# A change to a kernel

A Trainium2 kernel in Tile. Each change is traced through the code before it is run; then its result is given, and at the end why.

## The inputs

From the reference program:

~~~python
D_MODEL = 1024
BATCH = 1
SEQ = 512
DEPTH = 2
N_MIXERS = 4
RMS_EPS = 1e-6
LN_EPS = 1e-5
NEG_INF = -1e30
BIG = 1e9
D_FF = -(-8 * D_MODEL // (3 * 256)) * 256
CONV_WIDTH = 31
NSA_HEAD_DIM = 64
NSA_HEADS = D_MODEL // NSA_HEAD_DIM
NSA_KV_GROUPS = 4
NSA_CMP_BLOCK = 32
NSA_CMP_STRIDE = 16
NSA_SLC_BLOCK = 64
NSA_TOP_N = 16
NSA_LOCAL_BLOCKS = 2
NSA_WINDOW = 512
NSA_Q_CHUNK = 32
NSA_PROJ = NSA_HEADS * NSA_HEAD_DIM + 6 * NSA_KV_GROUPS * NSA_HEAD_DIM + 3 * NSA_HEADS
ROPE_THETA = 500000.0
ROPE_DIMS = NSA_HEAD_DIM // 4
S5_GROUP = 16
S5_STATE = 64
S5_N_GROUPS = D_MODEL // S5_GROUP
POOL_WINDOWS = (2, 4, 8, 16)
POOL_GROUP = D_MODEL // len(POOL_WINDOWS)
kernel_name = 'hybrid_conv_nsa_s5_pool_trunk'
~~~

The reference program's inputs, by name, type and shape:

~~~text
x: float32 [1, 512, 1024]
positions: int32 [512]
norm_mix: float32 [2, 1024]
norm_ffn: float32 [2, 1024]
ffn_w_in: float32 [2, 1024, 5632]
ffn_w_out: float32 [2, 2816, 1024]
conv_w_in: float32 [1, 1024, 2048]
conv_b_in: float32 [1, 2048]
conv_w_dw: float32 [1, 31, 1024]
conv_b_dw: float32 [1, 1024]
conv_ln_g: float32 [1, 1024]
conv_ln_b: float32 [1, 1024]
conv_w_out: float32 [1, 1024, 1024]
nsa_w_in: float32 [1, 1024, 2608]
nsa_q_gain: float32 [1, 64]
nsa_k_gain: float32 [1, 3, 64]
nsa_cmp_pos: float32 [1, 2, 32, 64]
nsa_cmp_w1: float32 [1, 2, 2048, 64]
nsa_cmp_b1: float32 [1, 2, 64]
nsa_cmp_w2: float32 [1, 2, 64, 64]
nsa_w_out: float32 [1, 1024, 1024]
s5_lam_re: float32 [0, 64, 64]
s5_lam_im: float32 [0, 64, 64]
s5_log_step: float32 [0, 64]
s5_b_re: float32 [0, 64, 64, 16]
s5_b_im: float32 [0, 64, 64, 16]
s5_c_re: float32 [0, 64, 16, 64]
s5_c_im: float32 [0, 64, 16, 64]
s5_d: float32 [0, 1024]
s5_w_glu: float32 [0, 1024, 2048]
s5_b_glu: float32 [0, 2048]
pool_w: float32 [0, 4, 256, 256]
pool_scale: float32 [0, 1024]
~~~

## The kernel

This version passes the check below. Parts that the changes do not touch are left out, as marked.

~~~python
import math
from contextlib import ExitStack
import numpy as np
import concourse.bass as bass
import concourse.tile as tile
from concourse import mybir
from concourse._compat import with_exitstack
F32 = mybir.dt.float32
F32R = mybir.dt.float32r
BF16 = mybir.dt.bfloat16
I32 = mybir.dt.int32
AF = mybir.ActivationFunctionType
ALU = mybir.AluOpType
AX = mybir.AxisListType
PSUM = bass.MemoryType.PSUM
P = 128
T = 512
D = 1024
NK = 8
# ... lines 20 to 24 left out
NEG = -1e30
# ... lines 26 to 31 left out
V_QG, V_KG, V_CB = 72, 73, 76
V_INVF, V_SGN, V_ISR, V_NISR = 78, 79, 80, 81
NVEC = 82
C_ID = 0
# ... lines 36 to 43 stand in the diff
NNSA = N_E + 768
DVE_CONV = (0, 1)
PE_CONV = (2, 3, 4, 5, 6, 7)
LN_ORDER = (0, 1)
# ... lines 48 to 53 left out
PH_B = 48
NPH = PH_B + 8 * len(PE_CONV)
# ... lines 56 to 62 left out
BESIDE = {
    2: {"b": "vc w"},
    3: {"b": "w r0 r1"},
    4: {"b": "w r2", 3: "m1 h1"},
    5: {"b": "w i1 f0 r3", 6: "y0 e0"},
# ... lines 68 to 87 stand in the diff
NST = NF - NREG
NB = 7
EARLY = 3
SROWS = tuple(range(3, 11))
# ... lines 92 to 95 left out
ROW_SLOT = {f: ("gah", "gal", "S2", "gbh", "gbl")[i % 5] for i, f in enumerate(RROWS[3:13])}
ROW_AT = {1: (21, 11), **{j: (RROWS[j + 2],) for j in range(2, 11)}}
RAW_AT = {2: 0, 4: 1, 6: 2, 8: 3}
SUM_AT = {3: 0, 5: 1, 7: 2, 9: 3}
FINISHED = 2
TABLES_AT = {8: 0, 9: 1, 10: 2, 11: 3, 12: 4}
# ... lines 102 to 108 stand in the diff
ASIDE = 32
BEFORE_SW = 24
SKEW = 4
def _two_pi_pieces():
    rest, out = 2.0 * math.pi, []
    for _ in range(4):
# ... lines 115 to 117 left out
        out.append(piece)
        rest -= piece
    out.append(float(np.float32(rest)))
    return out
class Ordered:
    def __init__(self, tc, eng, on):
        self.tc, self.eng, self.on = tc, eng, on
    def __getattr__(self, name):
        f = getattr(self.eng, name)
# ... lines 127 to 134 left out
def strands(z, n=T):
    return z.rearrange("p (c a b) -> p c b a", a=2, b=n // 2) if n < z.shape[1] else z.rearrange("p (a b) -> p b a", a=2)
def stored(z, n=T):
    return z.rearrange("p (c a b) -> p c a b", a=2, b=n // 2) if n < z.shape[1] else z.rearrange("p (a b) -> p a b", a=2)
def source(z, n=T):
    return z.rearrange("p (c b a) -> p c a b", a=2, b=n // 2) if n < z.shape[1] else z.rearrange("p (b a) -> p a b", a=2)
@with_exitstack
def trunk(ctx: ExitStack, tc: tile.TileContext, A, out):
    order = [False]
    nc = Engines(tc, order)
    cst = ctx.enter_context(tc.tile_pool(name="cst", bufs=1))
    ctx.enter_context(tc.tile_pool(name="edge", bufs=1, side="right")).tile([P, EDGE], F32, name="edge")
    xp = ctx.enter_context(tc.tile_pool(name="xp", bufs=1))
    wp = ctx.enter_context(tc.tile_pool(name="wp", bufs=3))
    tp = ctx.enter_context(tc.tile_pool(name="tp", bufs=2))
    hx = [ExitStack()]
    hps = [hx[0].enter_context(tc.tile_pool(name="hp", bufs=1, reuse_waits="tile"))]
    cnt = [0]
    def nm(s):
        cnt[0] += 1
        return f"{s}_{cnt[0]}"
# ... lines 156 to 192 left out
    raws, split, los = {}, {}, set()
# ... lines 194 to 205 left out
    def w_dma(i, eng=None):
        if i in raws or i >= len(units):
            return
        ap, cols, _ = units[i]
        t = wp.tile([P, 1024], F32, tag="wr", name=f"wr{i}")
        (eng or nc.sync).dma_start(t[:, :cols], ap)
        raws[i] = t
    def w_hi(i):
# ... lines 214 to 216 left out
        _, cols, c0 = units[i]
        hi = wp.tile([P, 1024], F32R, tag="wh", name=f"wh{i}", bufs=2)[:, c0:]
        lo = wp.tile([P, 1024], F32R, tag="wl", name=f"wl{i}", bufs=2)[:, c0:]
        parted(after(nc.scalar.activation(hi[:, :cols], raws[i][:, :cols], AF.Copy), pin.get(AF)))
        split[i] = (hi, lo)
    def w_lo(i=None):
# ... lines 223 to 226 left out
        hi, lo = split[i]
# ... lines 228 to 251 left out
    cb = cx0.enter_context(tc.tile_pool(name="cb", bufs=1, side="right"))
    ph = cb.tile([P, NPH], F32, name="ph")
# ... lines 254 to 256 left out
    cc = cst.tile([P, NCST], F32, name="cc")
# ... lines 258 to 260 left out
    ident = cc[:, C_ID:C_ID + 128]
# ... lines 262 to 271 left out
        held(nc.tensor.matmul(ps, wh, xh, start=first, stop=False))
        held(nc.tensor.matmul(ps, wh, xl, start=False, stop=False))
        held(nc.tensor.matmul(ps, wl, xh, start=False, stop=last))
# ... lines 275 to 286 left out
    def warm(ps, n, behind=None):
        for _ in range(n):
# ... lines 289 to 296 left out
        held(nc.scalar.activation(put(hh[m]), take(x[m]), AF.Copy, scale=g))
        held(nc.vector.scalar_tensor_tensor(put(hl[m]), take(x[m]), g, put(hh[m]), ALU.mult, ALU.subtract))
    def sum_x(m, acc, eng=None, on_v=False):
# ... lines 300 to 306 left out
    def finish_x(m, gcol, acc, eng=None):
# ... lines 308 to 315 left out
        ps = pool.tile([P, T], F32, tag=tag, name=nm("ssq"))
# ... lines 317 to 359 left out
        ps = pool.tile([P, T], F32, tag=tag, name=nm("pp"))
# ... lines 361 to 369 left out
    def conv_module():
        acc = new_acc()
        with ExitStack() as cx:
            cp = cx.enter_context(tc.tile_pool(name="cp", bufs=1, side="right"))
# ... lines 374 to 399 left out
            def first_w():
                cols = units[0][1]
                state["next"] = 1
                hi, lo = split[0]
# ... lines 404 to 410 left out
            hi, lo = (wp.tile([P, 1024], F32R, tag=t, name=f"{t}0", bufs=2) for t in ("wh", "wl"))
# ... lines 412 to 460 left out
                gr = ct.tile([P, T], F32, tag="A", bufs=3, name=f"gr{i}")
# ... lines 462 to 522 left out
            def conv_ev(i, ps, g0, n):
                ce, nb, _ = sh["g", i]
# ... lines 525 to 538 left out
            def ln_shift(i):
# ... lines 540 to 543 left out
                s2 = cp.tile([P, 8, 64], F32, tag="c", bufs=3, name="s2")[:16]
# ... lines 545 to 552 left out
                q = ct.tile([P, T], F32, tag="A", name=f"lsq{i}", bufs=3)
# ... lines 554 to 557 left out
                    sh["ps"] = pa.tile([P, T], F32, tag="pst", name="lnst", bufs=1)
                for e, z in enumerate((vch[LN_ORDER[n]], q)):
                    r0 = 64 * (n % 2) + 32 * e
                    pe(nc.tensor.matmul(sh["ps"][r0:r0 + 32], onesb[:, :32], z, start=n < 2, stop=n >= NLN - 2))
# ... lines 562 to 680 left out
            po = cx.enter_context(tc.tile_pool(name="po", bufs=6, space=PSUM, reuse_waits="tile"))
# ... lines 682 to 691 left out
                lny[i] = ct.tile([P, T], F32, tag="A", bufs=3, name=f"lny{i}")
# ... lines 693 to 726 left out
    def ffn(acc, gnext, layer, between=None):
        gcol = (V_NF0, V_NF1)[layer]
        H = T // 2
        def pe(ins):
            return ins if order[0] else tc.keep_in_program_order(ins)
        with ExitStack() as cx:
            fp = cx.enter_context(tc.tile_pool(name="fp", bufs=1, side="right", reuse_waits="tile"))
            ft = cx.enter_context(tc.tile_pool(name="ft", bufs=1, side="right", reuse_waits="tile"))
            pm = cx.enter_context(tc.tile_pool(name="fpm", bufs=6, space=PSUM, reuse_waits="tile"))
            pa = cx.enter_context(tc.tile_pool(name="fpa", bufs=2, space=PSUM, reuse_waits="tile"))
# ... lines 737 to 740 left out
            sw = sx.enter_context(tc.tile_pool(name="sw", bufs=1, side="right", reuse_waits="tile"))
# ... lines 742 to 756 left out
            ah, al, ys = {}, {}, {}
# ... lines 758 to 762 left out
            def new_y(f):
                k = f - EARLY - 1
                if f < EARLY or k >= 2 * NK:
                    ys[f] = tp.tile([P, T], F32, tag="sq", name=nm("y"))
                elif k < 0:
                    ys[f] = fp.tile([P, T], F32, tag=f"y{f}", name=nm("y"))
                else:
                    ys[f] = hps[0].tile([P, T], F32, tag=f"h{'hl'[k // NK]}{k % NK}", name=nm("y"))
# ... lines 771 to 786 left out
            def operand_z(c):
# ... lines 788 to 791 left out
                h_, l_ = (ball[:, SKEW + (2 * c + i) * NB * H:SKEW + (2 * c + i + 1) * NB * H] for i in range(2))
# ... lines 793 to 818 left out
            S, S2, raw, part = {}, {}, {}, {}
# ... lines 820 to 825 left out
            def s_pre(n):
                if n < NALL:
                    S[n] = sw.tile([P, 2 * T], F32, tag="S", bufs=3, name=nm("S"))
# ... lines 829 to 836 left out
                    t = S2[n] = sw.tile([P, 2 * T], F32, tag="S2", name=nm("S2"))
                    pe(eng.tensor_tensor(t[:, :T], S[n][:, :T], w[:, :T], ALU.add))
                    pe(eng.tensor_tensor(t[:, T:], t[:, :T], w[:, T:2 * T], ALU.add))
            def s_part(n, key, *of):
                h_ = sw.tile([P, len(of) * T], F32R, tag=key + "h", name=nm("sh"))
                l_ = sw.tile([P, len(of) * T], F32R, tag=key + "l", name=nm("sl"))
# ... lines 843 to 882 left out
            def pair(n, prev):
                q = dict(n=n, a=bank())
                last = n == NST - 1
                w1 = next_w(False)
# ... lines 887 to 899 left out
                c1 = copied(q["a"], "c1")
# ... lines 901 to 937 left out
            def in_turn(*fs):
                def run():
                    for f, *z in fs:
                        f(*z)
# ... lines 942 to 975 left out
            hps[0] = hx[0].enter_context(tc.tile_pool(name="hp", bufs=1, reuse_waits="tile"))
# ... lines 977 to 979 left out
            rh, rw, pss = {}, {}, {}
# ... lines 981 to 990 left out
            def block(c, d, e, neg=False):
                h_, l_, e = stored(bh[c][:, d], H), stored(bl[c][:, d], H), source(e, H)
                if neg:
                    pe(nc.scalar.activation(h_, e, AF.Copy, scale=-1.0))
                    pe(nc.vector.scalar_tensor_tensor(l_, e, -1.0, h_, ALU.mult, ALU.subtract))
                else:
                    pe(nc.scalar.activation(h_, e, AF.Copy))
                    pe(nc.vector.tensor_tensor(l_, e, h_, ALU.subtract))
# ... lines 999 to 1072 left out
            def out_pair(n, prev):
                m0 = 2 * (n - NST)
# ... lines 1075 to 1077 left out
                w1 = next_w(False)
# ... lines 1079 to 1132 left out
    def rope_tables():
# ... lines 1134 to 1155 left out
        def sines():
# ... lines 1157 to 1159 left out
            nc.scalar.activation(cosT, n, AF.Sin, bias=halfpi, scale=-1.0)
        def scaled():
            g.tensor_scalar(sinT, sinT, v(V_SGN), None, ALU.mult)
            g.tensor_scalar(cosT, cosT, v(V_ISR), v(V_NISR), ALU.mult, ALU.add)
        return cosT, sinT, (load, turns, rest, sines, scaled)
    def nsa(acc, cosT, sinT, gnext):
        cx = ExitStack()
# ... lines 1167 to 1180 stand in the diff
            nc.sync.dma_start(z[:, :256], A["cn"][:, N_VM:N_VM + 256])
            ez = [qk.tile([64, T], F32, tag=t, name=nm("cne"), bufs=b) for t, b in (("q2", Q2B), ("sc", 1))]
            for i in range(2):
# ... lines 1184 to 1190 stand in the diff
                nc.gpsimd.memset(e_[64:].bitcast(F32), 0.0)
# ... lines 1192 to 1203 stand in the diff
            return a
        def qk_rs(C, a, n):
            p = C["p"]
            pt = p2.tile([P, 4, n], F32, tag="p2", name=nm("qat"))
            for t in range(4):
                (nc.tensor.matmul(pt[:, t, :], a[:, t * P:(t + 1) * P], C["sel"][:, 64:64 + n], start=True, stop=True))
            y2 = p.tile([P, 4, 2, 32], F32, tag="qy2", name=nm("qy2"))
            nc.gpsimd.memset(y2, 0.0)
            def chain():
                b = p.tile([P, 4 * n], F32, tag="qb", name=nm("qb"))
                nc.vector.scalar_tensor_tensor(b.rearrange("p (t n) -> p t n", t=4),
                                               box["ms"].unsqueeze(2).to_broadcast([P, 4, n]), RMS_EPS, pt,
                                               ALU.mult, ALU.add)
                y = rsqrt(p, b, P, 4 * n, "qr")
                nc.vector.tensor_copy(y2[:, :, :, :n], y.rearrange("p (t n) -> p t n", t=4).unsqueeze(2)
                                      .to_broadcast([P, 4, 2, n]))
# ... lines 1220 to 1239 stand in the diff
        qx = ExitStack()
        qk = pool(qx, "qk", 1, side="right", reuse_waits="tile")
        sx = ExitStack()
        kp = pool(sx, "kp", 1, side="right", reuse_waits="tile")
        w1 = {}
        def load_w1(c):
            t = ap_.tile([P, 2, 8, DH], F32, tag="w1v", name=f"w1_{c}", bufs=2)
            nc.sync.dma_start(t, A["cw1"][c])
            w1[c] = t
        kr = [qk.tile([P, 16, 2, 32], F32, tag="S", name=f"kr{c}", bufs=3) for c in range(2)]
        kb = {}
        C = consts(kp)
        w2 = kp.tile([P, 2, DH], F32, name="w2")
        def loads():
            for c in (1, 0):
                load_w1(c)
                for par in range(2):
                    nc.gpsimd.dma_start(w2[par * 64:par * 64 + 64, c], A["cw2"][c])
        ks, oT = [], []
        box = {}
# ... lines 1260 to 1279 left out
            sqs[e] = (qk.tile([P, T], F32, tag="q2", name=nm("qsq"), bufs=Q2B) if e in (4, 5) else
                      kp.tile([P, T], F32, tag="qsq", name=nm("qsq"), bufs=SQB))
# ... lines 1282 to 1285 left out
        def nsa_hooks():
            def late(m, *sums):
# ... lines 1288 to 1293 left out
            hs = {}
# ... lines 1295 to 1305 left out
        nc.gpsimd.tensor_copy(box["ms"], msq[0])
# ... lines 1307 to 1309 left out
            kb[c] = qk.tile([P, 8, 2, 66], F32, tag="S", name=f"kb{c}", bufs=3)
# ... lines 1311 to 1320 left out
        def behind(f):
            if box.get("steps"):
                later.append(f)
            else:
                f()
        def catch_up(n=9):
            for f in later[:n]:
                f()
            del later[:n]
        def rope_1(e):
            t1s[e] = kp.tile([P, T], F32, tag="t1", name=nm("t1"), bufs=1)
# ... lines 1332 to 1335 left out
        def ssq(ps, cs, sqs, n):
            lead = None
            for c, sq in reversed(list(zip(cs, sqs))):
                g, k = c % 4, c // 4
                z = (nc.tensor.matmul(ps[32 * g:32 * g + 32], C["sel"][:, 32 * k:32 * k + 32], sq, start=k == 0,
# ... lines 1341 to 1365 stand in the diff
                for hf in range(2):
                    for par in range(2):
                        (nc.tensor.matmul(z[par * 64:par * 64 + 64], w1[c][:, hf, q, :], kb[c][:, q, par, hf:hf + 65],
                                            start=q + hf == 0, stop=q + hf == 8))
# ... lines 1370 to 1388 left out
        def cmp_k():
            hid = box["hid", 0][0]
            for a in range(2):
                pk = p2.tile([P, DH], F32, tag="p2", name=nm("pk"))
                for par in range(2):
                    hs = slice(par * 64, par * 64 + 64)
                    nc.tensor.matmul(pk[hs, :32], w2[hs, 0, :], hid[hs, a, :], start=True, stop=True)
                kc = ap_.tile([P, 64], F32, name=f"kcb{a}")
# ... lines 1397 to 1401 left out
        def cmp_v1(a):
            h4 = box["h4", a] = kp.tile([P, 4, 32], F32, tag="h4", name=nm("h4"))
            nc.vector.tensor_copy(h4, box["hid", 1][0][:, a:a + 1, :].to_broadcast([P, 4, 32]))
        def cmp_v2(a):
            pks = box["pk", a] = [p2.tile([P, DH], F32, tag="p2", name=nm("pk")) for _ in range(2)]
            for par in range(2):
                hs = slice(par * 64, par * 64 + 64)
                nc.tensor.matmul(pks[par], box["h4", a][hs].rearrange("p r n -> p (r n)"), w2[hs, 1, :],
                                 start=True, stop=True)
        def cmp_v3(a):
            pks = box["pk", a]
            for jj in range(2):
                vm = kp.tile([P, P], F32, tag="vm", name=nm("vm"))
                for par in range(2):
                    b = jj * 128 + par * 64
                    nc.vector.tensor_tensor(vm[:, par * 64:par * 64 + 64], pks[par], C["z"][:, b:b + 64], ALU.mult)
                vch_ = ap_.tile([P, P], F32R, name=f"vch{a}{jj}")
                vcl_ = ap_.tile([P, P], F32R, name=f"vcl{a}{jj}")
# ... lines 1420 to 1450 stand in the diff
                nc.vector.tensor_reduce(m, s3, AX.X, ALU.max)
                nc.vector.tensor_tensor(s3, s3, m.unsqueeze(2).to_broadcast([P, 16, 32]), ALU.subtract)
                sf = sc.rearrange("p t j n -> p (t j n)")
                behind(lambda: nc.scalar.activation(sf, sf, AF.Exp))
            def soft_c():
                s3 = sc.rearrange("p t j (h n) -> p (t j h) n", h=2)
                l = qk.tile([P, 16], F32, tag="cl", name=nm("cl"), bufs=1)
                nc.vector.tensor_reduce(l, s3, AX.X, ALU.add)
                nc.vector.reciprocal(l, l)
                r0 = 2 * (p % 2)
                gv = gates[:, :, 8 * a:8 * a + 8].rearrange("p t (h r) -> p t r h", h=2)[:, :, r0:r0 + 2, :]
                lv = l.rearrange("p (t j h) -> p t j h", t=4, j=2)
                nc.vector.tensor_tensor(lv, lv, gv, ALU.mult)
# ... lines 1464 to 1482 stand in the diff
                extra[f]()
        def sums(name, cs, n):
            if ("sq", name) not in box:
                box["sq", name] = p2.tile([P, T], F32, tag="O", name=nm("psq"), bufs=1)
# ... lines 1487 to 1504 left out
        for c in range(2):
            extra[f"m{c}"] = lambda c=c: cmp_mlp(c)
            extra[f"h{c}"] = lambda c=c: cmp_hid_a(c)
            extra[f"i{c}"] = lambda c=c: cmp_hid_b(c)
            extra[f"f{c}"] = lambda c=c: cmp_v1(c)
            extra[f"y{c}"] = lambda c=c: cmp_v2(c)
            extra[f"e{c}"] = lambda c=c: cmp_v3(c)
        extra["yc"] = cmp_k
        extra["mv"] = lambda: cmp_move(0)
        extra["sK"] = lambda: (sums("k", range(4), 6), sums("k", (4, 5), 6))
        extra["s6789"] = lambda: sums(0, range(6, 10), 4)
        extra["sABCD"] = lambda: sums(1, range(10, 14), 4)
        for i, (g, n, scale) in enumerate((("k", 12, 1.0), (0, 8, -SCALE), (1, 8, -SCALE))):
            extra[f"a{g}"] = lambda g=g: box.update({("qa", g): qk_sum(C, box["sq", g])})
            extra[f"t{g}"] = lambda g=g, n=n: box.update({("qc", g): qk_rs(C, box["qa", g], n)})
            extra[f"c{g}"] = lambda g=g: box.update({("qr", g): box["qc", g]()})
            extra[f"b{g}"] = lambda g=g, scale=scale: box.update({("qy", g): qk_bc(C, box["qr", g], scale)})
        for e in range(2):
            extra[f"n{e}"] = lambda e=e: (norm_mm(e), norm_x(e))
# ... lines 1524 to 1538 stand in the diff
            if hi:
                w_hi(state["next"] + 1)
            square(e, ps)
        for e in range(2, 14):
            f = BESIDE[e]
            order[0] = True
            if e == 2:
                evacuate(1, pss[1], False)
                w_hi(state["next"] + 1)
                C["split"]()
            else:
                evacuate(e - 1, ps)
            n = state["next"]
            wh, wl = next_w(False)
            ps = px.tile([P, T], F32, tag="px", name=nm("pp"))
            run(f.get("b", ""))
# ... lines 1555 to 1566 left out
        vf = {}
        gates = ap_.tile([P, 4, 48], F32, name="gates")
        def v_mm(wn, pst, k0, n, w, hooks):
            wh, wl = wn
            both = w > 256
            for t in range(4):
                run(hooks[t])
                for k in range(k0, k0 + n):
# ... lines 1575 to 1578 left out
                    for o, (l, r) in enumerate(((hh, wh), (hh, wl), (hl, wh))):
                        nc.tensor.matmul(pst[t], l[k][:, tk], strands(r[:, c], w), start=st and o == 0, stop=sp and o == 2,
                                         skip_group_check=not both)
        def v_evac(hf, pst):
            br = 1 + hf
# ... lines 1584 to 1601 left out
        def sigm_a():
            g2 = gates.rearrange("p a b -> p (a b)")
            nc.vector.tensor_scalar(g2, g2, 80.0, None, ALU.min)
            nc.scalar.activation(g2, g2, AF.Exp)
        def sigm_b():
            g2 = gates.rearrange("p a b -> p (a b)")
            nc.vector.tensor_scalar(g2, g2, 1.0, None, ALU.add)
            nc.vector.reciprocal(g2, g2)
            some = cc[:, C_CMUL:C_CMUL + 128].rearrange("p (t n) -> p t n", t=4)[:, :, :1]
            nc.vector.tensor_tensor(gates[:, :, :16], gates[:, :, :16], some.to_broadcast([P, 4, 16]), ALU.mult)
        extra["ga"] = sigm_a
        extra["gb"] = sigm_b
        pst = [px.tile([P, VW[0]], F32, tag="px", name=nm("pv")) for _ in range(4)]
        gain(13, ps)
        square(13, ps)
# ... lines 1617 to 1708 stand in the diff
            o = ob[j]
            for kc in (2, 3, 1, 0):
# ... lines 1711 to 1718 stand in the diff
            if outs:
                j, o = outs.pop()
                h_ = op.tile([P, T], F32R, tag=f"o{j}", name=nm("oh"))
                l_ = oha.tile([P, T], F32R, name=nm("ol"))
                nc.scalar.activation(stored(h_), source(o), AF.Copy)
                behind(lambda: nc.vector.tensor_tensor(stored(l_), source(o), stored(h_), ALU.subtract))
                oh.append(h_)
                ol.append(l_)
        us = [(j, br) for j in range(8) for br in (1, 2)]
        N = len(us)
        fill_ = list(FILL)
        U = {}
        oh, ol = [], []
        pairs = {}
        def pair_(p, i):
            if i == 0:
# ... lines 1735 to 1741 stand in the diff
            extra[f"w{i}"] = lambda i=i: (w_hi(state["next"] + i), behind(lambda: w_lo(state["next"] + i)))
        extra["cu"] = catch_up
        extra["l"] = weigh_late
        extra["-"] = lambda: None
        def run_fill():
            catch_up()
            if fill_:
                run(fill_.pop(0).replace("+", " "))
# ... lines 1750 to 1822 stand in the diff
            po = pool(cxo, "apo", 8, space=PSUM, **rw)
            acc = new_acc()
            for m in range(NK):
                ps = proj_tile(po, "po", oh, ol)
# ... lines 1827 to 1834 left out
        ox.close()
        sx.close()
        qx.close()
        cx.close()
        return acc
    acc = conv_module()
    cx0.close()
# ... lines 1842 to 1850 left out
    hx[0].close()
def _constants():
    c = np.zeros((P, NCST), np.float32)
# ... lines 1854 to 1860 stand in the diff
        for k in range(6):
            z[32 * (k % 4) + 2 * (k // 4) + i, N_ST + 2 * k + i] = 1.0
            for b in (0, 32):
                z[b + 2 * k + i, N_E + k * 128 + i * 64:N_E + k * 128 + (i + 1) * 64] = 1.0
    n = np.arange(32)
    for t in range(4):
        tok = t * P + p
        ok = (16 * n[None, :] + 31 <= tok[:, None]) & (n[None, :] < NCMP)
        c[:, C_CADD + 64 * t:C_CADD + 64 * t + 64] = np.tile(np.where(ok, 0.0, NEG), (1, 2))
        c[:, C_CMUL + 32 * t:C_CMUL + 32 * t + 32] = ok
    for jj in range(2):
        for par in range(2):
            r0 = jj * 64 + par * 32
            z[r0:r0 + 32, N_VM + jj * 128 + par * 64:N_VM + jj * 128 + par * 64 + 64] = 1.0
    ph = np.zeros((P, NPH), np.float32)
    ph[p, p // 16] = 1.0 / D
# ... lines 1877 to 1880 left out
    return c, z, np.tile(np.eye(16, dtype=np.float32), (8, 1)), ph
# ... lines 1882 to 1884 left out
def _layout(a):
# ... lines 1886 to 1913 left out
    for n, i in enumerate(PE_CONV):
        o["ph"][:, PH_B + 8 * n:PH_B + 8 * n + 8] = np.tile(bdw[i], (8, 1))
# ... lines 1916 to 1921 left out
        for ph in range(8):
# ... lines 1923 to 1992 left out
~~~

## The check

Each version is built for the chip and then run in the instruction-level simulator with its race detector on. The run must end, and the outputs must be finite and agree with the reference within bounds. A version can fail by a data race, a semaphore race, a deadlock, NaN or inf, wrong values, a read of memory that it has not written, or a refusal by the build. The simulator fills memory that was never written with NaN and refuses most reads of bytes that still belong to an earlier tile. Tile gives a tile its slot at its first write; tiles of one tag take their slots in the order in which the code first writes them, while other ready work may be reordered; a deadlock over slots is found when the kernel is built. The race detector takes semaphore waits and drains, with what follows from them, as order. Queue order serves between TensorE's matmuls and transposes, except in the row-tile case below; on another engine it does not order a compute instruction's write after an earlier compute instruction's read, whatever the distance. It also counts as data races, when nothing orders them, two engines on one PSUM bank and 32-partition quadrant, reads included; two matmuls from different row tiles of one tiling mode into one bank and quadrant; and two Pool instructions in which different Q7 cores both read or both write the same 16 partitions, the cores being counted from each operand's start partition. A wait on an engine's compute instruction covers its earlier compute instructions. Most reads of SBUF or PSUM bytes last written under another tensor's name are refused, padding included.

## Change 1, to the kernel above

~~~diff
--- before.py
+++ after.py
@@ -36,8 +36,8 @@
 C_CADD = 128
 C_CMUL = C_CADD + 256
 NCST = C_CMUL + 128
-N_MASK = 0
-N_VM = 128
+N_MK = 0
+N_VM = 512
 N_SEL = N_VM + 256
 N_ST = N_SEL + 64
 N_E = N_ST + 12
@@ -68,20 +68,20 @@
     6: {"b": "w f1 r4", 4: "sK ak", 5: "y1", 6: "e1", 7: "tk"},
     7: {"b": "ck w", 5: "bk r5"},
     8: {2: "n0 n1 mv w r6", 6: "N2 N3"},
-    9: {"b": "x2 x3 d2 w r7", 4: "N4 N5 x4 x5"},
-    10: {"b": "w k2 d4", 2: "m0 h0", 4: "s6789 a0 r8", 7: "t0"},
+    9: {"b": "x2 x3 w r7", 4: "N4 N5 x4 x5"},
+    10: {"b": "w", 2: "m0 h0", 4: "s6789 a0 r8", 7: "t0"},
     11: {"b": "c0 w", 5: "b0 r9 i0"},
     12: {1: "q0 q1 w m0q r10", 5: "yc"},
-    13: {1: "q2 q3 w r11 k4", 5: "p0", 6: "p1"},
+    13: {1: "q2 q3 w r11", 5: "p0", 6: "p1"},
 }
 V_BESIDE = (
-    (("w r12", "st0", "p2m", "sABCD a1"), ("w sa", "t1", "r13 c1", ""), ("w", "", "", "")),
-    (("ga", "w", "s0", "s1 b1"), ("", "s2 s3 w", "gb s4 l", "s5 st1"), ("s6 l", "s7 l", "sc", "")))
+    (("w r12", "", "", "sABCD a1"), ("w sa", "t1", "r13 c1", ""), ("w", "", "", "")),
+    (("ga", "w", "s0", "b1"), ("s1", "w", "gb l", "s2"), ("s3", "l", "sc", "")))
 EVAC_V = ((1, 3), ())
 V_BANK = (2, 3, 0, 1)
-STK_P = (0,)
-FILL = ("tr0 P1.0  P1.1 P1.2  P1.3 P1.4  n4 P1.5+d3  k3+P2.0 n5  P2.1+d5 P2.2  k5 P2.4  n6 P2.5  P2.3 n7  "
-        "P3.0 P3.1  P3.2 P3.3  wd P3.4  P3.5 w0  w1").split()
+FILL = ("tr0 P1.0  P1.1 P1.2  - P1.3  n4 P1.4  P2.0 n5  P2.1 P2.2  - P2.3  n6 P2.4  n7 P3.0  "
+        "P3.1 P3.2  - P3.3  wd P3.4  w0 w1").split()
+HALF = (slice(0, 64), slice(64, P))
 SQB = 4
 Q2B = 4
 NREG = 4
@@ -102,7 +102,6 @@
 ROW_ORDER = {0: (0, 1, 2, 3, 4), NR - 1: (0, 1, 2, 7, 5, 6, 3, 4)}
 OUT_N = 256
 V_ASIDE = 28
-STK_ASIDE = 20
 A_ASIDE = 32
 EDGE = 24
 APART = 16
@@ -1167,14 +1166,8 @@
         def pool(cxx, name, bufs, **kw):
             return cxx.enter_context(tc.tile_pool(name=name, bufs=bufs, **kw))
         ap_ = pool(cx, "ap", 1, side="right", reuse_waits="tile")
-        mask = ap_.tile([P, T], F32, name="mask")
-        nc.gpsimd.memset(mask[:, :384], 0.0)
-        kst, klo, kcb, vcb = {}, {}, [], {}
-        kall = {}
-        def k_tile(kind, a):
-            if (kind, a) not in kall:
-                kall[kind, a] = ap_.tile([P, 2, T], F32R, name=f"{kind}{a}")
-            return kall[kind, a]
+        mk = ap_.tile([P, T], BF16, name="mk")
+        kcb, vcb = [], {}
         rot_n = [0]
         def consts(p):
             z = qk.tile([P, T], F32, tag="q2", name="cn", bufs=Q2B)
@@ -1184,7 +1177,8 @@
                 nc.sync.dma_start(ez[i][:, :384], A["cn"][:64, N_E + 384 * i:N_E + 384 * i + 384])
             sel = p.tile([P, 76], F32, name="sel")
             nc.sync.dma_start(sel, A["cn"][:, N_SEL:N_E])
-            nc.sync.dma_start(mask[:, 384:], A["cn"][:, N_MASK:N_MASK + 128])
+            mf = p.tile([P, T], F32, tag="t1", name="mf", bufs=1)
+            nc.sync.dma_start(mf, A["cn"][:, N_MK:N_MK + T])
             er = [ap_.tile([P, 4, P], F32R, name="er"), p.tile([P, 2, P], F32R, name="ek")]
             er = [er[0][:, c] for c in range(4)] + [er[1][:, c] for c in range(2)]
             for e_ in er:
@@ -1192,12 +1186,15 @@
             def split_c():
                 for c in range(6):
                     nc.scalar.activation(er[c][:64], ez[c // 3][:, c % 3 * 128:c % 3 * 128 + 128], AF.Copy)
+                nc.scalar.activation(mk, mf, AF.Copy)
             rots = []
             for i in range(2):
                 r_ = p.tile([P, T], F32, name=nm("rot"))
                 nc.gpsimd.memset(r_, 0.0)
                 rots.append(r_)
             return dict(z=z, sel=sel, er=er, rots=rots, p=p, split=split_c)
+        def two_banks(name):
+            return pT[0].tile([P, 2, T], F32, tag="T", name=nm(name))
         def qk_sum(C, ps):
             a = C["p"].tile([P, T], F32, tag="qsq", name=nm("qa"), bufs=SQB)
             nc.scalar.activation(a, ps, AF.Copy)
@@ -1220,20 +1217,26 @@
                 return y2
             return chain
         def qk_bc(C, y2, scale=1.0):
-            py = p2.tile([P, T], F32, tag="p2", name=nm("qyt"))
+            late_q = box.get("steps")
+            py = two_banks("qyt")[:, 0] if late_q else p2.tile([P, T], F32, tag="p2", name=nm("qyt"))
             for t in range(4):
                 (nc.tensor.transpose(py[:64, t * P:(t + 1) * P], y2[:, t].rearrange("p a n -> p (a n)"), ident))
             ys = ap_.tile([P, T], F32R, tag="qys", name=nm("qys"), bufs=1)
-            nc.gpsimd.memset(ys[64:].bitcast(F32), 0.0)
+            if not late_q:
+                nc.gpsimd.memset(ys[64:].bitcast(F32), 0.0)
             nc.scalar.activation(stored(ys[:64]), source(py[:64]), AF.Copy, scale=scale)
             nc.vector.scalar_tensor_tensor(stored(ys[32:64]), source(py[32:64]), scale, stored(ys[32:64]), ALU.mult,
                                            ALU.subtract)
             return ys
         def qk_bcast(c, y):
-            bc = p2.tile([P, T], F32, tag="p2", name=nm("bc"))
-            pe(nc.tensor.matmul(bc, C["er"][c], strands(y), start=True, stop=True))
+            if box.get("steps"):
+                bc = two_banks("bc")[:, 0]
+                pe(nc.tensor.matmul(bc, C["er"][c][:64], strands(y[:64]), start=True, stop=True))
+            else:
+                bc = p2.tile([P, T], F32, tag="p2", name=nm("bc"))
+                pe(nc.tensor.matmul(bc, C["er"][c], strands(y), start=True, stop=True))
             return bc
-        ppx, p2x = ExitStack(), ExitStack()
+        ppx, p2x, pT = ExitStack(), ExitStack(), []
         p2 = pool(p2x, "ap2", 3, space=PSUM, reuse_waits="tile")
         px = pool(ppx, "apx", 4, space=PSUM, reuse_waits="tile")
         op = pool(cx, "op", 1, side="right", reuse_waits="tile")
@@ -1341,25 +1344,6 @@
                                         stop=c + 4 >= n))
                 after(z, lead)
                 lead = lead or z
-        def split_1(q, eng, n=None):
-            hi, lo = (qk.tile([P, T], F32R, tag="q2", name=nm(z), bufs=Q2B) for z in ("qh", "ql"))
-            h_, l_, q = (hi, lo, q) if n is None else (stored(hi, n), stored(lo, n), source(q, n))
-            if eng is nc.scalar:
-                eng.activation(h_, q, AF.Copy)
-            else:
-                eng.tensor_copy(h_, q)
-            nc.gpsimd.tensor_tensor(l_, q, h_, ALU.subtract)
-            return hi, lo
-        def k_move(c):
-            box["k2", c] = split_1(ks[c], nc.scalar, P)
-        def k_stack(c):
-            br, a = divmod(c, 2)
-            for par in range(2):
-                hs = slice(par * 64, par * 64 + 64)
-                for z, q in zip(("kh", "kl"), box["k2", c]):
-                    t = k_tile(f"{z}{par}", a)[:, br - 1]
-                    for half in range(2):
-                        nc.sync.dma_start(t[half * 64:half * 64 + 64].bitcast(F32), q[hs].bitcast(F32))
         def cmp_mlp(c):
             z = p2.tile([P, 65], F32, tag="p2", name=nm("z"))
             for q in range(8):
@@ -1420,31 +1404,29 @@
                 nc.scalar.activation(vch_, vm, AF.Copy)
                 nc.vector.tensor_tensor(vcl_, vm, vch_, ALU.subtract)
                 vcb[a, jj] = (vch_, vcl_)
-        qst, pcT = {}, {}
+        pcT = {}
         def pe(ins):
             return ins if order[0] else tc.keep_in_program_order(ins)
         def q_pair(p):
             a = p // 2
             sc = qk.tile([P, 4, 2, 64], F32, tag="sc", name=nm("sc"), bufs=1)
-            def move(jj):
-                box["q2", jj] = split_1(oT[2 * p + jj], nc.gpsimd)
-            def stacks(jj):
-                S2 = qk.tile([P, 1088], F32R, tag="S", name=nm("St"), bufs=3)
-                hi, lo = box["q2", jj]
-                for par in range(2):
-                    hs = slice(par * 64, par * 64 + 64)
-                    S = qst[2 * p + jj, par] = S2[:, STK_ASIDE + par * T:STK_ASIDE + par * T + T]
-                    nc.sync.dma_start(S[hs].bitcast(F32), hi[hs].bitcast(F32))
-                    ls = slice(64 - par * 64, 128 - par * 64)
-                    nc.sync.dma_start(S[ls].bitcast(F32), lo[hs].bitcast(F32))
             def scores(jj):
                 q = oT[2 * p + jj]
-                ps = p2.tile([P, 4, 64], F32, tag="p2", name=nm("psc"))
-                for t in range(4):
-                    pe(nc.tensor.matmul(ps[:, t, :], q[:, t * P:(t + 1) * P], kcb[a], start=True, stop=True))
-                nc.vector.scalar_tensor_tensor(
-                    sc[:, :, jj, :], ps, -1.0,
-                    cc[:, C_CADD:C_CADD + 256].rearrange("p (t n) -> p t n", t=4), ALU.mult, ALU.add)
+                if p == 0:
+                    ps = p2.tile([P, 4, 64], F32, tag="p2", name=nm("psc"))
+                    for t in range(4):
+                        pe(nc.tensor.matmul(ps[:, t, :], q[:, t * P:(t + 1) * P], kcb[a], start=True, stop=True))
+                    ps = ps.rearrange("p t (h n) -> p h t n", h=2)
+                else:
+                    ps = two_banks("psc")
+                    for t in range(4):
+                        for par, hs in enumerate(HALF):
+                            pe(nc.tensor.matmul(ps[:, par, 32 * t:32 * t + 32], q[hs, t * P:(t + 1) * P],
+                                                kcb[a][hs, 32 * par:32 * par + 32], start=True, stop=True))
+                    ps = ps[:, :, :128].rearrange("p h (t n) -> p h t n", t=4)
+                nc.vector.tensor_tensor(sc[:, :, jj, :].rearrange("p t (h n) -> p h t n", h=2),
+                                        cc[:, C_CADD:C_CADD + 256].rearrange("p (t h n) -> p h t n", t=4, h=2), ps,
+                                        ALU.subtract)
             def soft_a():
                 s3 = sc.rearrange("p t j (h n) -> p (t j h) n", h=2)
                 m = qk.tile([P, 16 + APART], F32, tag="cm", name=nm("cm"), bufs=1)[:, :16]
@@ -1464,19 +1446,21 @@
                 nc.gpsimd.tensor_tensor(
                     s3, s3, l.unsqueeze(2).to_broadcast([P, 16, 32]), ALU.mult)
             def trans():
-                pt = p2.tile([P, T], F32, tag="p2", name=nm("pct"))
+                pt = two_banks("pct")
                 for t in range(4):
-                    pe(nc.tensor.transpose(pt[:, t * P:(t + 1) * P], sc[:, t].rearrange("p j n -> p (j n)"), ident))
+                    for h, hs in enumerate(HALF):
+                        pe(nc.tensor.transpose(pt[:, h, 64 * t:64 * t + 64], sc[hs, t].rearrange("p j n -> p (j n)"),
+                                               ident[hs, hs]))
+                pt = pt[:, :, :256].rearrange("p h (t i) -> p h t i", t=4)
                 ph = q3[1].tile([P, T], F32R, tag="pch", name=nm("pch"))
                 pl = q3[1].tile([P, T], F32R, tag="pcl", name=nm("pcl"))
-                nc.scalar.activation(stored(ph), source(pt), AF.Copy)
-                behind(lambda: nc.vector.tensor_tensor(stored(pl), source(pt), stored(ph), ALU.subtract))
+                zh, zl = (z.rearrange("p (t h i) -> p h t i", t=4, h=2) for z in (ph, pl))
+                nc.scalar.activation(zh, pt, AF.Copy)
+                behind(lambda: nc.vector.tensor_tensor(zl, pt, zh, ALU.subtract))
                 pcT[p] = (ph, pl)
             if p == 0:
-                return move, scores, stacks, soft_a, soft_c, trans
-            return [lambda: (move(0), scores(0)), lambda: (stacks(0), scores(1)),
-                    soft_a if p < 3 else lambda: (move(1), soft_a()),
-                    lambda: stacks(1), soft_c, trans, lambda: move(1)]
+                return scores, soft_a, soft_c, trans
+            return [lambda: scores(0), lambda: scores(1), soft_a, soft_c, trans]
         extra, bcs = {}, {}
         def run(z):
             for f in z.split():
@@ -1524,15 +1508,11 @@
         for e in range(2, 6):
             extra[f"N{e}"] = lambda e=e: norm_mm(e)
             extra[f"x{e}"] = lambda e=e: norm_x(e)
-            extra[f"d{e}"] = lambda e=e: k_move(e)
-            extra[f"k{e}"] = lambda e=e: k_stack(e)
         for j in range(8):
             extra[(f"q{j}", f"n{j}")[j > 3]] = lambda e=j + 6: (norm_mm(e), norm_x(e))
         def first_pair():
-            move, scores, stacks, soft_a, soft_c, trans = q_pair(0)
-            extra.update(p0=lambda: scores(0), p1=lambda: scores(1), st0=lambda: stacks(0), st1=lambda: stacks(1),
-                         p2m=lambda: move(1), sa=soft_a, sc=soft_c, tr0=trans)
-            move(0)
+            scores, soft_a, soft_c, trans = q_pair(0)
+            extra.update(p0=lambda: scores(0), p1=lambda: scores(1), sa=soft_a, sc=soft_c, tr0=trans)
         extra["m0q"] = first_pair
         def evacuate(e, ps, hi=True):
             gain(e, ps)
@@ -1617,92 +1597,98 @@
         rope_1(13)
         v_half(0, [pst[i] for i in V_BANK], *V_BESIDE[0])
         ppx.close()
+        p2x.close()
         sx.close()
         ax = ExitStack()
         rw = dict(reuse_waits="tile")
         q3 = [pool(sx, "q3r", 2, side="right", **rw)]
-        pS = [pool(ax, "apS", 2, space=PSUM, **rw)]
+        pT.append(pool(ax, "apT", 1, space=PSUM, **rw))
+        pS = pool(ax, "apS", 2, space=PSUM, **rw)
         pvx = ExitStack()
         pv = pool(pvx, "apv", 1, space=PSUM, **rw)
         def offs(t):
             return P * t * (t + 1) // 2
         P0 = ap_.tile([P, 4, P], F32, tag="kr1", name="P0")
-        def begin(j, par, br):
-            ms = qk.tile([P, 8], F32, tag="mx", name=nm("mx"), bufs=8)
-            return dict(j=j, par=par, br=br, mx=ms[:, :4], sm=ms[:, 4:])
+        def begin(j):
+            ms = qk.tile([P, 2, 2, 2, 4], F32, tag="mx", name=nm("mx"), bufs=3)
+            return [dict(j=j, br=br, all=ms[:, 0], mx=ms[:, 0, br - 1], sm=ms[:, 1, br - 1]) for br in (1, 2)]
         def room(U):
-            U["P"] = q3[U["br"] - 1].tile([P, 1280], F32, tag="Pm", name=nm("Pm"), bufs=2)
-        def block(U, t):
+            U["P"] = [q3[U["br"] - 1].tile([P, 1280], F32, tag="Pm", name=nm("Pm"), bufs=2) for _ in range(2)]
+        def block(U, par, t):
             if t == 0 and U["br"] == 2:
-                return P0[:, 2 * (U["j"] % 2) + U["par"]]
-            return U["P"][:, offs(t):offs(t) + P * (t + 1)]
-        n_s = [0]
+                return P0[:, 2 * (U["j"] % 2) + par]
+            return U["P"][par][:, offs(t):offs(t) + P * (t + 1)]
         late = []
         def score(U, t):
-            j, par, br = U["j"], U["par"], U["br"]
+            j, br = U["j"], U["br"]
             w = P * (t + 1)
-            def peak(U, s):
-                nc.vector.tensor_tensor_reduce(block(U, t), s, mask[:, T - w:], 1.0, 3e38, ALU.add, ALU.min,
-                                               U["mx"][:, t:t + 1])
-            def power(U):
-                Pt = block(U, t)
-                nc.scalar.activation(Pt, Pt, AF.Exp, bias=U["mx"][:, t:t + 1], scale=-1.0,
-                                     accum_out=U["sm"][:, t:t + 1])
-                if t % 2 == 0:
-                    late.append((U, t))
-            if t == 0 and br == 2:
-                power(U)
-                return
-            stk = qst[j, par][:, t * P:(t + 1) * P]
-            n_s[0] += 1
-            ps = pS[len(pS) > 1 and n_s[0] % 3 == 2].tile([P, T], F32, tag="S", name=nm("S"))
-            ks = [kall[f"{z}{par}", j // 4] for z in ("kh", "kl")]
-            if t == 0:
-                o, ks = ps[:, :2 * P], [z[:, :, :P].rearrange("p r (a b) -> p r b a", a=2) for z in ks]
-            else:
-                o, ks = ps[:, :w], [strands(z[:, br - 1, :w], P) for z in ks]
-            for i, z in enumerate(ks):
-                pe(nc.tensor.matmul(o, stk, z, start=i == 0, stop=i == 1))
-            peak(U, ps[:, :w])
-            power(U)
-            if t == 0:
-                peak(U["next"], ps[:, P:2 * P])
+            def power(U, c):
+                for par in range(2):
+                    nc.scalar.activation(block(U, par, t), ps[:, par, c:c + w], AF.Exp, bias=U["mx"][:, par, t:t + 1],
+                                         scale=-1.0, accum_out=U["sm"][:, par, t:t + 1])
+            if t or br == 1:
+                ps = pS.tile([P, 2, T], F32, tag="S", name=nm("S"))
+                for i, b in enumerate((br,) if t else (1, 2)):
+                    for par, hs in enumerate(HALF):
+                        pe(nc.tensor.matmul(ps[:, par, i * w:(i + 1) * w], oT[j][hs, t * P:(t + 1) * P],
+                                            ks[2 * b + j // 4][hs, :w], start=i == 0, stop=False, skip_group_check=True))
+                n = 1 if t else 2
+                for k in range(2):
+                    for par, hs in enumerate(HALF):
+                        m = mk[hs, 256 + k * P:256 + k * P + P]
+                        pe(nc.tensor.matmul(ps[:, par, w - P:w - P + n * P].rearrange("p (b k) -> p b k", b=n),
+                                            mk[hs, k * P:k * P + P], m.unsqueeze(1).to_broadcast([64, n, P]),
+                                            start=False, stop=k == 1, skip_group_check=True))
+                if t:
+                    nc.vector.tensor_reduce(U["mx"][:, :, t], ps[:, :, :w], AX.X, ALU.min)
+                    power(U, 0)
+                else:
+                    nc.vector.tensor_reduce(U["all"][:, :, :, 0].rearrange("p b h -> p h b"),
+                                            ps[:, :, :2 * P].rearrange("p h (b k) -> p h b k", b=2), AX.X, ALU.min)
+                    power(U, 0)
+                    power(U["next"], P)
+            if t % 2 == 0:
+                late.append((U, t))
         def weigh_late():
             if late:
                 weigh(*late.pop(0))
         def weigh(U, t):
-            j, par, br = U["j"], U["par"], U["br"]
+            j, br = U["j"], U["br"]
             a, r = divmod(j, 4)
-            h = 4 * (2 * a + par) + r
-            sm = U["sm"][:, t:t + 2]
+            sm = U["sm"][:, :, t:t + 2]
             nc.vector.reciprocal(sm, sm)
             for k in (1, 0):
-                Pt = block(U, t + k)
-                nc.gpsimd.tensor_scalar(Pt, Pt, sm[:, k:k + 1], gates[:, t + k, br * 16 + h:br * 16 + h + 1],
-                                        ALU.mult, ALU.mult)
-        def flip(parts, tag, eng):
-            pt = p2.tile([P, T], F32, tag="p2", name=nm("T"))
-            t_ = box["q4"].tile([P, T], F32, tag=tag, name=nm("t"), bufs=2 if tag != "t2" else 1)
-            c = 0
-            for u, kc in parts:
-                n = T - P * kc
-                u[kc] = t_[:, c:c + n]
-                for t in range(kc, 4):
-                    pe(nc.tensor.transpose(pt[:, c:c + P], block(u, t)[:, P * kc:P * kc + P], ident))
-                    c += P
-            if eng is nc.vector:
-                eng.tensor_copy(t_, pt)
-            else:
-                eng.activation(t_, pt, AF.Copy)
+                for par in range(2):
+                    Pt = block(U, par, t + k)
+                    c = br * 16 + 4 * (2 * a + par) + r
+                    nc.gpsimd.tensor_scalar(Pt, Pt, sm[:, par, k:k + 1], gates[:, t + k, c:c + 1], ALU.mult, ALU.mult)
+        def flip(U, ts, eng):
+            if "T" not in U:
+                U["T"] = box["q4"].tile([P, 8, 4, 2, 64], F32, tag="t", name=nm("t"))
+            pt = two_banks("T")
+            b = 0
+            for t in ts:
+                n = 2 * (t + 1)
+                for i in range(n):
+                    kc, par = divmod(i, 2)
+                    for h, hs in enumerate(HALF):
+                        pe(nc.tensor.transpose(pt[:, h, 64 * (b + i):64 * (b + i) + 64],
+                                               block(U, par, t)[hs, P * kc:P * kc + P], ident[hs, hs]))
+                o = U["T"][:, :n, t].rearrange("p b h i -> p h b i")
+                z = pt[:, :, 64 * b:64 * (b + n)].rearrange("p h (b i) -> p h b i", i=64)
+                if eng is nc.vector:
+                    eng.tensor_copy(o, z)
+                else:
+                    eng.activation(o, z, AF.Copy)
+                b += n
         ob, outs = {}, []
-        def values(Us):
-            j, br = Us[0]["j"], Us[0]["br"]
+        def values(U):
+            j, br = U["j"], U["br"]
             a = j // 4
             if br == 1:
-                ob[j] = (p2, pO)[j % 2].tile([P, T], F32, tag="O", name=nm("O"), bufs=1)
+                ob[j] = pO.tile([P, T], F32, tag="O", name=nm("O"))
                 ph, pl = pcT[j // 2]
                 ch, cl = vcb[a, j % 2]
-                ph, pl = strands(ph), strands(pl)
                 pe(nc.tensor.matmul(ob[j], ch, ph, start=True, stop=False))
                 pe(nc.tensor.matmul(ob[j], ch, pl, start=False, stop=False))
                 pe(nc.tensor.matmul(ob[j], cl, ph, start=False, stop=False))
@@ -1711,8 +1697,8 @@
                 last = br == 2 and kc == 0
                 for par in range(2):
                     g = slice((2 * a + par) * DH, (2 * a + par + 1) * DH)
-                    pe(nc.tensor.matmul(o[par * 64:par * 64 + 64, P * kc:], vf[br][:, kc, g], Us[par][kc], start=False,
-                                        stop=last))
+                    z = U["T"][:, 2 * kc + par, kc:].rearrange("p t h i -> p (t h i)")
+                    pe(nc.tensor.matmul(o[par * 64:par * 64 + 64, P * kc:], vf[br][:, kc, g], z, start=False, stop=last))
                 if last:
                     outs.append((j, o))
         def out_parts():
@@ -1735,7 +1721,7 @@
                 pairs[p] = q_pair(p)
             pairs[p][i]()
         for p in range(1, 4):
-            for i in range(7):
+            for i in range(5):
                 extra[f"P{p}.{i}"] = lambda p=p, i=i: pair_(p, i)
         extra["wd"] = lambda: [w_dma(state["next"] + i) for i in range(3)]
         for i in range(2):
@@ -1750,73 +1736,50 @@
         def start(n):
             j, br = us[n]
             if br == 1:
-                U[n], U[n + 1] = ([begin(j, par, b) for par in range(2)] for b in (1, 2))
-                for u, z in zip(U[n], U[n + 1]):
-                    u["next"] = z
-            for u in U[n]:
-                room(u)
+                U[n], U[n + 1] = begin(j)
+                U[n]["next"] = U[n + 1]
+            room(U[n])
         start(0)
-        for i, (par, t) in enumerate((par, t) for par in range(2) for t in (3, 2, 1, 0)):
-            extra[f"s{i}"] = lambda par=par, t=t: box.update(S=score(U[0][par], t))
+        for i, t in enumerate((3, 2, 1, 0)):
+            extra[f"s{i}"] = lambda t=t: score(U[0], t)
         box["steps"] = True
         pvs = [pv.tile([P, T], F32, name=nm("pv")) for _ in range(2)]
         v_half(1, [pvs[t // 2][:, t % 2 * 256:t % 2 * 256 + 256] for t in range(4)], *V_BESIDE[1])
         pvx.close()
         hx[0].close()
-        pS.append(pool(ax, "apS2", 1, space=PSUM, **rw))
-        pO = pool(ax, "apO", 1, space=PSUM, **rw)
+        pO = pool(ax, "apO", 2, space=PSUM, **rw)
         ox = ExitStack()
         pool(ox, "aside", 1, side="right").tile([P, APART], F32, name="aside")
         oha = pool(ox, "oha", 1, side="right", **rw)
         q3.append(pool(ax, "q3", 2, **rw))
         box["q4"] = pool(ax, "q4", 2, **rw)
         for n in range(1, N + 2):
-            S = n < N
-            F = n <= N
-            if S:
+            def sc_(t):
+                if n < N:
+                    score(U[n], t)
+            def flip_(ts, eng):
+                if n <= N:
+                    flip(U[n - 1], ts, eng)
+            if n < N:
                 start(n)
-            def sc_(par, *ts):
-                if S:
-                    for t in ts:
-                        score(U[n][par], t)
+            flip_((3,), nc.vector)
+            sc_(3)
+            weigh_late()
+            sc_(2)
+            catch_up()
             if n > 1:
-                weigh_late()
-            if n in (3, 7):
-                run(f"P{n // 4 + 1}.6")
-            sc_(0, 3, 2, 1)
-            if n == 1:
-                weigh_late()
-            if n > 1:
-                catch_up()
                 values(U.pop(n - 2))
-            sc_(0, 0)
-            if F:
-                ua, ub = U[n - 1]
-                flip(((ua, 2), (ub, 2)), "t2", nc.vector if n == 1 else nc.scalar)
+            flip_((2,), nc.vector)
+            weigh_late()
+            sc_(1)
             run_fill()
-            if F:
-                flip(((ua, 1), (ua, 3)), "t1", nc.vector)
-            weigh_late()
-            sc_(1, 3)
-            if F:
-                flip(((ub, 1), (ub, 3)), "t1", nc.vector)
-            weigh_late()
-            if n == 1:
-                catch_up(1)
-            sc_(1, 2, 1, 0)
-            weigh_late()
-            if n != 4:
-                run_fill()
-            if F:
-                flip(((ua, 0),), "t0", nc.vector if n == N - 1 else nc.scalar)
-                flip(((ub, 0),), "t0", nc.scalar)
-            if n == 4:
-                run_fill()
+            flip_((1, 0), nc.scalar)
+            sc_(0)
             out_parts()
+            run_fill()
         catch_up()
         order[0] = False
         ax.close()
-        p2x.close()
         hx[0] = ExitStack()
         hps[0] = pool(hx[0], "hp2", 1, reuse_waits="tile")
         with ExitStack() as cxo:
@@ -1854,7 +1817,11 @@
     z = np.zeros((P, NNSA), np.float32)
     p = np.arange(P)
     c[:, C_ID:C_ID + 128] = np.eye(P)
-    z[:, N_MASK:N_MASK + 128] = np.where(p[None, :] > p[:, None], -NEG, 0.0)
+    h = np.arange(64)
+    for k in range(2):
+        for i in range(2):
+            z[64 * i + h, N_MK + P * k + 64 * k + h] = 1.0
+            z[64 * i:64 * i + 64, N_MK + 256 + P * k:N_MK + 384 + P * k] = np.where(p[None, :] > 64 * k + h[:, None], -NEG, 0.0)
     for i in range(2):
         for k in range(2):
             z[i * 64:(i + 1) * 64, N_SEL + k * 32 + 2 * k + i] = 1.0 / DH
~~~

### Trace

1. Hunks in order.
 - Constants: `N_MK = 0`, `N_VM = 512`. The `cn` columns shift, and `NNSA` follows.
 - BESIDE, V_BESIDE and FILL lose the d/k/st/p2m words. `s0`..`s3` and `P{p}.0`..`.4` remain. `HALF` is new.
 - nsa setup: `mask` and `kall` go. `mk` is BF16 [P,512] in `ap_`, and `mf` is in `kp` under tag "t1".
 - `two_banks`: pool apT, tag "T", [P,2,T] F32, two PSUM banks.
 - `qk_bc`, `qk_bcast`, `scores` and `trans` move to "T" once late.
 - PSUM pools: p2 closes early; apT has bufs 1, apS bufs 2 at two banks each, apO bufs 2.
 - `score`, `weigh`, `flip` and `values` are rewritten for both halves together. `box["q4"]` gets a 16 KiB tile, twice.
 - The main loop is reordered.
 - `_constants`: the mask becomes selector and penalty blocks.

2. Words against definitions. FILL uses `-`, tr0, n4..n7, P1..P3 with .0 to .4, wd, w0 and w1. `for i in range(5)` defines .0 to .4, and `q_pair` returns five entries. V_BESIDE uses s0..s3, from `enumerate((3, 2, 1, 0))`. No removed word remains.

3. Mask values. The stationary `mk[hs, k*P:k*P+P]` holds 1 at [h, 64k+h]. The moving block holds 1e30 where column > 64k+h. Over k=0,1, query row q gets 1e30 where key > q. All products are finite (0 or 1e30). The scores carry -SCALE, so `ALU.min` followed by `scale=-1.0` is a proper softmax. Correct.

4. Written bits in `score`. At t=0, br=1, b=1 starts columns 0:128. The matmul for b=2 has start=False on columns 128:256, whose bits the first start cleared, so it overwrites. The mask adds on 0:256. At t=3, w=512 fills one bank and the mask lands on 384:512. par 0 uses rows 0:64 into bank 0 and par 1 rows 64:128 into bank 1, so different row tiles never share a bank. The PSUM page of the Trainium skill gives both rules.

5. PSUM count. First stage: px 4 + p2 3 + O 1 = 8. Second stage: T 2 + S 4 + pv 2 = 8. After `pvx.close()`: T 2 + S 4 + O 2 = 8. It fits. The pair-0 scores use p2 at e=13, before `p2x.close()`; `t1` in V_BESIDE[0] does too.

6. Does skipping the memset expose NaN in ys[64:]? Group 1's `b1` runs after `box["steps"] = True`, and n4..n7 read `strands(y[:64])` with `C["er"][c][:64]`. Rows 64 and up are never read there. The earlier groups still memset.

7. Are keys alive late? The old d3 and d5 read ks[3] and ks[5] in FILL, after `sx.close()`. The tile lines of ks, ks[2] and ks[4] included, are left out. P0's tag "kr1" also depends on them. No fault is shown. `mf` shares "t1" with `rope_1`; whether `rope_1(0)` precedes `C["split"]()` is not printed either.

8. Tag "T" has one slot: `pT.append(pool(ax, "apT", 1, ...))`. Its users are flip, qyt, bc, psc and pct. Which of them leaves a reader for later? `trans` does: `nc.scalar.activation(zh, pt, AF.Copy)` comes at once, but `behind(lambda: nc.vector.tensor_tensor(zl, pt, zh, ALU.subtract))` goes to `later`, since `steps` is true. The pct slot is free only after that subtract.

9. First trip, n=1. The middle `run_fill` runs tr0, so the subtract is pending. Then `flip_((1, 0), nc.scalar)` takes "T": its transposes need the subtract. `sc_(0)` on U[1] (br 2, t 0) issues no matmul or reduce. The closing `run_fill` calls `catch_up`, which issues the subtract. Nothing is placed on VectorE between, and ScalarE's zh copy precedes the flip's copy. The subtract can go first, so this trip passes.

10. Middle trip. Two words are used per n: n=1 tr0, P1.0; n=2 P1.1, P1.2; n=3 `-`, P1.3; n=4 n4, P1.4. P1.4 is `trans` at the very end of n=4. Its `run_fill` called `catch_up` before `run`, so the subtract stays in `later`. Now n=5: `start(5)`, then `flip_((3,), nc.vector)`. The flip does `pt = two_banks("T")`, eight blocks of transposes by halves, then `eng.tensor_copy(o, z)` on VectorE. Next come `sc_(3)` with its reduce, `weigh_late`, `sc_(2)`, and only then `catch_up()` issuing the subtract.
 - TensorE transposes of flip wait for the slot, hence for the subtract.
 - The VectorE `tensor_copy` waits for the transposes.
 - The subtract stands behind that `tensor_copy` in VectorE's code order.

11. Can the scheduler lift the subtract above the copy? `order[0] = True` is set in the e loop, and the next printed change is `order[0] = False` after the main loop. `nc = Engines(tc, order)` wraps the engines. `pe` returns `ins` untouched when `order[0]` holds, and `ffn` applies the same `pe` to `nc.vector` and `nc.scalar` instructions, so the ordered mode has to cover VectorE. The body of `Ordered` is left out, but this usage shows its effect. VectorE therefore keeps copy, reduce, subtract in that order and the cycle closes. The reduce of `sc_(3)` also needs matmuls placed behind the blocked transposes.

12. The same shape recurs: P2.4 ends n=8 and P3.4 ends n=12, each followed by `flip_((3,), nc.vector)`. The old code took three-slot p2 tiles, so a pending reader left two other slots.

13. Remaining places. `flip` writes `o` for t over 2(t+1) blocks; `values` reads block 2kc+par for t from kc up, all written. In `flip((1, 0))`, 4+2=6 blocks of 64 columns fit one bank per half. `trans` stores (t h i), plain token order, and `values` no longer uses strands there. `scores` writes the h halves into banks 0 and 1 by row tile. SBUF: q4 grows about 22 KiB, while kall frees 32 KiB and mask 2 KiB against mk's 1 KiB.

14. Weighing. Arithmetic, banks and words hold. The fault is the one-slot "T" whose pct reader is deferred past a VectorE copy that needs the slot. It depends on VectorE being kept in program order, which the use of `pe` indicates. Slot cycles are found when the kernel is built, ahead of any value check. The forecast is a deadlock over tag "T" between n=4 and n=5.

Verdict before the run: it deadlocks (chance of passing: 27 in 100).

### Result

The version deadlocked.

~~~text
DeadlockException: Deadlock detected!
Tile wr95_9118 (needed by I-9119, InstDMACopy from kernel.py::210) is waiting for a slot of tag 'wr' of pool 'wp' (bufs=3); all of that tag's slots are held by wr92_7042, wr93_7104, wr94_7174.
Tile T_752_7730 (needed by I-7731, InstMatmult from kernel.py::127) is waiting for a slot of tag 'T' of pool 'apT' (bufs=1); all of that tag's slots are held by pct_746_7715.
If the tiles on a line above must be live at the same time, raise bufs= for their tag or give some of them another tag.
  line 1955, in kernel: with tile.TileContext(nc, schedule_with_timeline_sim=True) as tc:
~~~

## Trying a fix

Step 10 found it: pct_746, holding the one slot of 'T' in 'apT', is P1.4's tile; T_752, four counted names after pch and pcl, is trip 5's first flip. The 'wr' line likely follows. The pct subtract must precede that flip's copy; issuing it in `trans` serves every pair.

~~~diff
--- before.py
+++ after.py
@@ -1457,5 +1457,5 @@
                 zh, zl = (z.rearrange("p (t h i) -> p h t i", t=4, h=2) for z in (ph, pl))
                 nc.scalar.activation(zh, pt, AF.Copy)
-                behind(lambda: nc.vector.tensor_tensor(zl, pt, zh, ALU.subtract))
+                nc.vector.tensor_tensor(zl, pt, zh, ALU.subtract)
                 pcT[p] = (ph, pl)
             if p == 0:
~~~

The subtract now needs only its own transposes and the zh copy, both earlier in code, so no later flip can stand ahead of it, for pairs 0 to 3 alike. No tile or bank is added. The printed users of 'T' then all read at once, and n4 already got past its slot. The 'wr' wait should clear with it. The risk is a later fault that the deadlock hid, in values, races or left-out lines. Chance of passing: 66 in 100.

The patched version passed the check.

The build orders every instruction and the check passes, not run on a chip. The patch cures the fault and gives up only the deferral of this subtract. "The printed users of 'T' then all read at once" claims more than is printed: the reader of `bc` stands in left-out lines, so that part is a guess. Laying the 'wr' wait to this cycle, as the cause does with "likely", agrees with the pass.

## Why change 1 failed

The rule is that a slot comes free only after every access to its tile, and no such access may stand, in an engine's kept order, behind an instruction that waits, directly or through another engine, for the slot's next tile. Tile's release of a tile, which depends on all its accessors, gives it. Before the change `pct` came from `p2`, whose tag "p2" had three slots, so a subtract left pending across the trip boundary held only one of them.

On a chip. The build stops while the instructions are being ordered, so no program exists and nothing reaches a chip.

On a chip. The build stops while the instructions are being ordered, so no program exists and nothing reaches a chip.

The trace in hindsight. Steps 8 and 10 decided the case, and they hold. Step 9's clearing of n=1 holds as well: the next flip there is copied by ScalarE, and the closing `run_fill` issues the subtract before VectorE meets another user of the slot. Step 12's repeats recount correctly; their names have the same spacing, so it is being the first that points to n=5.

Step 11 rested on the left-out body of `Ordered`; the deadlock supports its reading that VectorE keeps code order. Step 7 left open the life of `ks`, the `kr1` tag and the order of `mf` against `rope_1`; the patched version keeps those lines and passes, so the check objects to none of them.

To carry over. When a change moves a tile to a tag with fewer slots, list every deferred reader (`behind`, `later`) and check that it is issued before the tile that must take its slot makes the reader's in-order engine wait, directly or through another engine; walk the trips where the deferral crosses a loop boundary.
